# A change to a kernel

A Trainium2 kernel in raw Bass. Each change is traced through the code before it is run; then its result is given, and at the end why.

## The inputs

From the reference program:

~~~python
D_MODEL = 1024
BATCH = 1
SEQ = 256
DEPTH = 2
N_MIXERS = 2
N_RWKV_LAYERS = (DEPTH + 1) // 2
N_ATTN_LAYERS = DEPTH // 2
RMS_EPS = 1e-6
N_MOD = 6
RWKV_HEAD = 64
RWKV_HEADS = D_MODEL // RWKV_HEAD
D_DECAY_LORA = 64
D_AAA_LORA = 64
D_GATE_LORA = 128
RWKV_GN_EPS = 64e-5
N_DIRS = 2
N_SHIFT_MIX = 6
ATTN_GROUPS = ((128, 1), (512, 4), (2048, 16))
N_GROUPS = len(ATTN_GROUPS)
ATTN_HEADS = 8
ATTN_HEAD_DIM = D_MODEL // ATTN_HEADS
QKV_WIDTH = N_GROUPS * 3 * ATTN_HEADS * ATTN_HEAD_DIM
Q_BLOCK = 64
NEG_INF = -1e30
N_EXPERT_GROUPS = 4
EXPERTS_PER_GROUP = 8
TOP_K_INNER = 2
D_EXPERT = D_MODEL // 4
GRID_W = 64
CTX_LEN = 256
N_MIXERS_2 = 3
N_MOD_2 = 9
NORM_EPS = 1e-6
D_FF = 2816
FFT_GROUPS = 8
FFT_GROUP_W = D_MODEL // FFT_GROUPS
RET_HEADS = D_MODEL // 256
RET_DK = D_MODEL // RET_HEADS
RET_DV = 2 * RET_DK
RET_HK = RET_HEADS * RET_DK
RET_HV = RET_HEADS * RET_DV
RET_CHUNK = 128
ROPE_BASE = 10000.0
ROPE_FREQS = RET_DK // 4
S5_GROUP = 16
S5_STATE = 64
def setup_inputs(seed=0):
    out = dict(first_inputs(seed))
    for name, value in second_inputs(seed + 1).items():
        if name != "x":
            out[name + "_2"] = value
    return out
def setup_inputs(seed=0):
    import zlib
    import numpy as np
    out = dict(_drawn_inputs(seed))
    spreads = {}
    factors = {'norm_tm_g': 4.731,
     'rw_w1': 2.727,
     'rw_w2': 2.856,
     'rw_ln_w': 7.3,
     'rw_ln_b': 31.014,
     'moe_router_g_b': 34.595,
     'moe_router_e_b': 34.355,
     'final_g': 2.745,
     'norm_g_2': 5.314,
     'final_norm_g_2': 8.622,
     'norm_cm_g': 7.6}
    for name, (base, spread) in spreads.items():
        noise = np.random.default_rng([zlib.crc32(name.encode()), seed]).standard_normal(out[name].shape)
        drawn = base * np.exp(spread * noise) if base else spread * noise
        out[name] = jnp.asarray(drawn.astype(out[name].dtype))
    for name, factor in factors.items():
        out[name] = (out[name] * factor).astype(out[name].dtype)
    return out
~~~

## The kernel

This version passes the check below. Parts that the changes do not touch are left out, as marked.

~~~python
from contextlib import ExitStack
import itertools
import numpy as np
import concourse.bass as bass
from concourse import mybir
F = mybir.dt.float32
ALU = mybir.AluOpType
ACT = mybir.ActivationFunctionType
AX = mybir.AxisListType
R = mybir.dt.float32r
NS = 4
MORE = 10
SW = 2048
HW = 1024
# ... lines 15 to 137 left out
class Marks:
    def __init__(self, sem):
        self.sem, self.n, self.at, self.first = sem, 0, {}, True
    def up(self, key):
        self.n += 1
        self.note(key)
        return self.sem, 1
# ... lines 145 to 147 left out
    def of(self, key):
        if self.first:
            return self.sem, self.at.get(key, 1)
        return self.sem, self.at[key]
    def again(self):
        self.n, self.first = 0, False
class Waits:
    def __init__(self, e):
        self.e, self.seen = e, {}
    def wait_ge(self, sem, count):
        if count > self.seen.get(id(sem), 0):
            self.seen[id(sem)] = count
            self.e.wait_ge(sem, count)
class Counted:
    def then_inc(self, *a):
        return self
    def wait_ge(self, *a):
        return self
# ... lines 166 to 187 left out
    def dma_start(self, *a, **k):
        return self
    def indirect_dma_start(self, *a, **k):
        return self
class Banks:
# ... lines 193 to 197 left out
    def take(self, w, use, at=None):
# ... lines 199 to 204 left out
        for marks, key in self.ends.get(self.held.get(at), ()):
            w.wait_ge(*marks.of(key))
# ... lines 207 to 209 left out
    def of(self, use):
        return self.where[use]
    def emptied(self, use, marks, key):
        had = self.ends.setdefault(use, [])
        if (marks, key) not in had:
            had.append((marks, key))
class Stream:
    def __init__(self, net, name, specs, bufs, gate, prior):
        self.net, self.name, self.bufs, self.prior = net, name, bufs, prior
        self.chunks = []
        for pieces, width in specs:
            n = width // HW
            i = net.slot(pieces, width, net.wlo, (name, len(self.chunks) + n - 1), gate)
            gate = None
# ... lines 224 to 233 left out
    def act_to(self, e, w, to):
        net, nb = self.net, len(self.bufs)
        while self.na < min(len(self.chunks), to):
            n = self.na
            w.wait_ge(*net.landed(self.chunks[n][0]))
# ... lines 239 to 252 left out
        net, nb = self.net, len(self.bufs)
# ... lines 254 to 297 left out
class Norm:
    def __init__(self, net, name, T, xc, halves=(), early=False, parts=True, keep=None, at=None, view=lambda x: x,
                 c0=0, table=True, prior=None):
        self.net, self.name, self.T, self.xc, self.pooled = net, name, T, xc, False
        self.c0, self.table, self.prior = c0, table, prior
        self.view = view
        self.halves, self.early, self.parts, self.keep = halves, early, parts, keep
# ... lines 305 to 310 left out
        net = self.net
# ... lines 312 to 321 left out
        net, s = self.net, self.net.sqsum[:, self.c0:self.c0 + self.T]
# ... lines 323 to 330 left out
        net = self.net
# ... lines 332 to 360 left out
        net = self.net
# ... lines 362 to 366 left out
        net, r = self.net, self.root()
# ... lines 368 to 375 left out
        net, r = self.net, self.root()
# ... lines 377 to 394 left out
    def dve_with(self, e, w, ws, side):
        self.dve_gain(e, w)
        self.dve_root(e, w, ws)
        for n in range(self.n):
# ... lines 399 to 401 left out
            if n % 2:
                ws.dve_to(e, w, min(side, (n + 1) // 2 if len(self.halves) > 1 else 1 + n // 2))
# ... lines 404 to 406 left out
    def act_apply(self, e, w, n):
        net, (c, k) = self.net, divmod(n, len(self.halves))
        c0, g, mod, jsh, jsc, mj = self.halves[k]
        tmp, S = net.nt[n % 2], mod[:, jsh + c:jsh + c + 1]
        w.wait_ge(*net.vecs.of((self.name, "scaled", n)))
        if self.keep is not None:
# ... lines 413 to 417 left out
    def dve_gain(self, e, w):
        net = self.net
        for k, (c0, g, mod, jsh, jsc, mj) in enumerate(self.halves):
# ... lines 421 to 435 left out
    def dve_scaled(self, e, w, n):
        net, (c, k) = self.net, divmod(n, len(self.halves))
        c0, g, mod, jsh, jsc, mj = self.halves[k]
# ... lines 439 to 459 left out
    def dve_low(self, e, w, n):
        net = self.net
        c, k = n // len(self.halves), n % len(self.halves)
        c0, g, mod, jsh, jsc, mj = self.halves[k]
# ... lines 464 to 467 left out
    def ready(self, w, c=7):
        w.wait_ge(*self.net.vecs.of((self.name, "low", len(self.halves) * (c + 1) - 1)))
    def all_kept(self):
        return self.net.acts.of((self.name, "kept", self.n - 1))
class Halves:
    def __init__(self, first, second):
        self.first, self.second = first, second
# ... lines 475 to 516 left out
        first, second = self.both()
# ... lines 518 to 529 left out
        first, second = self.both()
# ... lines 531 to 539 left out
    def pe_start(self, e, w, net, ws, uses, join, square):
        first, second = self.both()
        wts, bs, done = [], [], [0] * len(uses)
        for k in range(8):
            for x, use in enumerate(uses):
# ... lines 545 to 565 left out
class Mods:
    JOBS = (("ada_w", 0, 6), ("ada_w", 1, 6), ("w_mod_2", 0, 9), ("w_mod_2", 1, 9))
    def __init__(self, net):
        self.net = net
        self.outs = [[net.modA[0]], [net.modA[1]], [net.modB[0], net.modC[0]], [net.modB[1], net.modC[1]]]
        self.bias = [net.vc("ada_b0", 0, 48), net.vc("ada_b1", 0, 48), net.vc("bmod0", 0, 72), net.vc("bmod1", 0, 72)]
        self.halves = [(j, 8 * cb + 4 * hf) for j, (_, _, n) in enumerate(self.JOBS) for cb in range(n) for hf in range(2)]
        self.specs = [[(self.JOBS[j][0], (self.JOBS[j][1],), 128 * (4 * kq + q), 128 * o + 256 * f, 256, 256 * q) for q in range(4)]
                      for j, o in self.halves for f in range(2) for kq in range(2)]
        self.halves = self.halves[:24]
        self.specs = self.specs[:4 * len(self.halves)]
        self.steps = 2 * len(self.halves)
    def at(self, i):
        if NM <= i < EARLY:
            return self.early[i - NM]
        return self.net.mring[:, (i % NM) * HW:(i % NM) * HW + HW]
    def landed(self, i):
        if i < EARLY:
            return self.net.s_early[i], 16
        return self.net.s_mring[i % NM], 16 * ((i - EARLY) // NM + 1)
    def act_columns(self, e, w):
        net = self.net
        w.wait_ge(*net.vecs.of("column room"))
        e.activation(net.cz[:, :, 0], net.vc("c", 0, 8), ACT.Silu).then_inc(*net.acts.up("silu"))
    def pe_step(self, e, w, s, at=None):
        net, n = self.net, s // 2
        if s % 2 == 0:
            j, _ = self.halves[n]
            b = net.banks.take(w, ("mod rows", n), at)
            w.wait_ge(*net.acts.of("silu"))
            for x in range(4):
                f, kq, i = x // 2, x % 2, 4 * n + x
                w.wait_ge(*self.landed(i))
# ... lines 599 to 609 left out
        net, n = self.net, s // 2
# ... lines 611 to 616 left out
    def dve_step(self, e, w, s):
        net, n = self.net, s // 2
        if s % 2:
            j, o = self.halves[n]
# ... lines 621 to 624 left out
            if n:
                w.wait_ge(*net.vecs.of(("mod half", n - 1)))
# ... lines 627 to 629 left out
            for v, out in enumerate(self.outs[j]):
                m = e.tensor_tensor(out[:, o:o + 4], sums[:, :, v], self.bias[j][:, o:o + 4], ALU.add)
            m.then_inc(*net.vecs.up(("mod half", n)))
# ... lines 633 to 639 left out
    def fetch(self, e, w, i):
        net = self.net
        if i >= len(self.specs):
            return
        if i >= EARLY:
            w.wait_ge(*net.sums.of("mods room"))
            w.wait_ge(*net.sums.of(("mod rows", i - NM if i >= EARLY + NM else i % NM)))
        e.dma_start(self.at(i), net.wmod[i]).then_inc(self.landed(i)[0], 16)
class Dots:
    def __init__(self, net, name, blocks, rooms, spreads, products, lag):
        self.net, self.name, self.rooms, self.spreads, self.products, self.lag = net, name, rooms, spreads, products, lag
        every = [(j, cb) for j, (_, _, n) in enumerate(Mods.JOBS) for cb in range(n)]
        self.chunks = [(b, every[b][0], 8 * every[b][1] + o) for b in blocks for o in range(8)]
        wanted = lambda j, o: 1 if j == 3 and o >= 40 else 2
        self.turns = [(i, v) for i, (_, j, o) in enumerate(self.chunks) for v in range(wanted(j, o))]
        self.steps = len(self.turns)
    def room(self, i):
        return self.rooms[i % len(self.rooms)]
    def landed(self, i):
        return self.net.s_dots[self.name, i % len(self.rooms)], 16 * (i // len(self.rooms) + 1)
    def key(self, *what):
        return ("dots", self.name) + what
    def last(self, s):
        return s + 1 == self.steps or self.turns[s + 1][0] != self.turns[s][0]
    def act_spread(self, e, w):
        net = self.net
        for v, spread in enumerate(self.spreads):
            w.wait_ge(net.s_spread[self.name], 16 * len(self.spreads))
            e.activation(spread, spread, ACT.Silu).then_inc(*net.acts.up(self.key("spread", v)))
    def dve_step(self, e, w, s):
        net, (i, v) = self.net, self.turns[s]
        b, j, o = self.chunks[i]
        outs = net.mods.outs[j]
        w.wait_ge(*self.landed(i))
# ... lines 674 to 676 left out
        e.scalar_tensor_tensor(out=self.products, in0=self.room(i), scalar=1.0, in1=self.spreads[v], op0=ALU.mult, op1=ALU.mult,
# ... lines 678 to 685 left out
    def pool_start(self, e, w):
        net = self.net
        for v, spread in enumerate(self.spreads):
# ... lines 689 to 694 left out
    def fetch(self, e, w, i):
        net = self.net
# ... lines 697 to 700 left out
        e.dma_start(self.room(i), net.wdot[8 * (self.chunks[0][0] - 12) + i]).then_inc(self.landed(i)[0], 16)
# ... lines 702 to 709 left out
                self.step(e, w, self.s, **kw)
                self.s += 1
    def until(self, e, w, blocks, **kw):
        while self.s < 4 * blocks:
            self.go(e, w, 1, **kw)
class Net:
    def __init__(self, nc, ctx, args):
        self.nc, self.args = nc, args
        sem = lambda n: ctx.enter_context(nc.semaphore(n))
        self.s_ring = [sem(f"s_ring{i}") for i in range(NS + MORE)]
        self.s_mring = [sem(f"s_mring{i}") for i in range(NM)]
        self.s_drawn = [sem(f"s_drawn{i}") for i in range(8)]
        self.s_early = [sem(f"s_early{i}") for i in range(EARLY)]
        self.s_vec, self.s_ones, self.s_x = sem("s_vec"), sem("s_ones"), sem("s_x")
        self.s_in, self.s_out, self.s_ctx = sem("s_in"), sem("s_out"), sem("s_ctx")
        self.s_fc, self.s_ac, self.s_rc, self.s_mc = sem("s_fc"), sem("s_ac"), sem("s_rc"), sem("s_mc")
        self.s_lw = [sem(f"s_lw{i}") for i in range(3)]
        self.s_dots = {(n, i): sem(f"s_{n}_dots{i}") for n in ("attn", "ffn") for i in range(3)}
        self.s_spread = {n: sem(f"s_{n}_spread") for n in ("attn", "ffn")}
        self.sums = Marks(sem("s_psum_written"))
        self.acts = Marks(sem("s_act_written"))
        self.vecs = Marks(sem("s_dve_written"))
        self.pools = Marks(sem("s_pool_written"))
        self.whi, self.wlo = Marks(sem("s_weights_high")), Marks(sem("s_weights_low"))
        self.marks = [self.sums, self.acts, self.vecs, self.pools, self.whi, self.wlo]
        self.banks = Banks()
        self.slots, self.specs, self.streams, self.stages = [], [], [], []
        self.base, self.n_t, self.top = 16512, 0, 0
        self.ps = ctx.enter_context(nc.psum_tensor("ps", [128, 8, 512], F))
        v3 = self.v3
        self.ring = self.take(NS * SW)
# ... lines 741 to 746 stand in the diff
        self.XW = v3(self.take(4096), 512)
        self.top += -self.top % 8
        o = self.top
        self.UW = v3(self.take(4096), 512)
        self.ULf = self.take(4096)
        self.top = o
# ... lines 753 to 755 left out
        self.mring = self.take(NM * HW)
        self.mrow = self.take(512)
        self.cz = self.take(512)[:, 0:256].rearrange("p (k v) -> p k v", k=8)
        self.mtail = self.take(HW, at=self.m_at + NM * HW)
# ... lines 760 to 772 left out
        quarter = [self.mring[:, HW * x:HW * x + HW] for x in range(4)]
# ... lines 774 to 777 left out
    def take(self, n, dt=F, at=None):
        if at is None:
# ... lines 780 to 802 left out
    def wbufs(self, nb, mods=True, T=256):
        pair = lambda: (self.rview(HW, 48 if T == 256 else 32), self.rview(HW, 48 if T == 256 else 32))
# ... lines 805 to 810 left out
    def stream(self, name, specs, bufs, gate=None, prior=None):
        self.streams.append(Stream(self, name, specs, bufs, gate, prior))
        return self.streams[-1]
    def slot(self, what, width, marks, key, gate=None):
        room = min(self.rooms, key=lambda x: self.turn[x])
        if isinstance(what, list):
            assert all(off + w <= width for *_, w, off in what)
            self.specs.append(what)
            what = ("chunk", len(self.specs) - 1)
        i = len(self.slots)
# ... lines 821 to 835 stand in the diff
        i, room = len(self.slots), NS + x
# ... lines 837 to 850 stand in the diff
    def begin(self, w, stage):
        if stage:
            w.wait_ge(*self.sums.of((stage - 1, "end")))
            w.wait_ge(*self.acts.of((stage - 1, "end")))
            w.wait_ge(*self.vecs.of((stage - 1, "end")))
            w.wait_ge(*self.pools.of((stage - 1, "end")))
            w.wait_ge(*self.whi.of((stage - 1, "end")))
            w.wait_ge(*self.wlo.of((stage - 1, "end")))
    def sp(self, e, w):
        a = self.args
        e.dma_start(self.vec, a["vec"]).then_inc(self.s_vec, 16)
        e.dma_start(self.cst[:, 0:256], a["cst"][:, 0:256]).then_inc(self.s_ones, 16)
        e.dma_start(self.XW[:, :, 0:256], a["x"]).then_inc(self.s_x, 16)
        for i in range(EARLY):
# ... lines 865 to 883 stand in the diff
    def again(self):
        for m in self.marks:
            m.again()
        self.restart()
    def restart(self):
        self.banks.again()
        mods = self.mods
# ... lines 891 to 898 left out
def in_turn(streams, delay):
    live, n = list(streams), 0
    while live:
        for g in list(live):
            if n < delay and g is live[-1]:
                continue
            if next(g, StopIteration) is StopIteration:
# ... lines 906 to 917 left out
class RwkvIn(Stage):
    SIDE = 5
    JOIN = (0, 1, 2, 4, 6)
    def __init__(self, net, i):
        self.net = net
        v3, f = net.v3, net.take
        net.top = net.arena
        net.r, net.k, net.v, net.kk = (v3(f(2048), 256) for _ in range(4))
        net.oacc = v3(f(2048), 256)
        net.wT, net.aT, net.kinv = f(256), f(256), f(256)
        net.gT = v3(f(512), 256)
        net.lw0 = f(1024)
        net.rw_at = net.top
# ... lines 931 to 933 left out
        net.mods.early = [x[:, HW * h:HW * h + HW] for x in flat for h in range(2)]
# ... lines 935 to 937 left out
        self.raw = [net.slot([(name, (0, z), 128 * q, 0, 64, 128 * q + 64 * z) for q in range(8) for z in range(2)], HW,
                             net.sums, ("rkv", 24 + x)) for x, name in enumerate(("rw_w1", "rw_a1"))]
        self.raw.append(net.slot([("rw_g1", (0, z), 128 * q, 0, 128, HW * z + 128 * q) for z in range(2) for q in range(8)], SW,
# ... lines 941 to 951 left out
        net, ws = self.net, self.ws
# ... lines 953 to 967 left out
    def pe(self, e, w):
        net, ws = self.net, self.ws
# ... lines 970 to 973 left out
        net.bg_pe.s = 8
# ... lines 975 to 987 left out
        net.sums.note("mods room")
# ... lines 989 to 995 left out
        for n in range(24, 28):
            j = min(n - 24, 2)
            b = net.banks.take(w, ("rkv", n))
            w.wait_ge(*net.landed(self.raw[j]))
            wt = net.ring_at(self.raw[j])[:, HW * (n // 27):HW * (n // 27) + HW]
# ... lines 1001 to 1005 left out
        net, o, c = self.net, 256 * (j % 2), slice(q * n, q * n + n)
# ... lines 1007 to 1011 left out
        net = self.net
# ... lines 1013 to 1015 left out
    def act(self, e, w):
        net, ws = self.net, self.ws
# ... lines 1018 to 1048 left out
        for x, (dst, fn) in enumerate(((net.wT, ACT.Tanh), (net.aT, ACT.Copy), (net.gT[:, 0, :], ACT.Sigmoid), (net.gT[:, 1, :], ACT.Sigmoid))):
            self.act_out(e, w, 24 + x, dst, fn)
    def dve_mix(self, e, w, j, q, n):
        net = self.net
# ... lines 1053 to 1060 left out
        net, o, c = self.net, 256 * (j % 2), slice(q * n, q * n + n)
# ... lines 1062 to 1064 left out
    def dve(self, e, w):
        net, ws = self.net, self.ws
        e.memset(net.cz, 0.0).then_inc(*net.vecs.up("column room"))
        e.memset(self.hp[:, :, 0:258:257], 0.0).then_inc(*net.vecs.up("shift room"))
# ... lines 1069 to 1072 left out
        w.wait_ge(*net.vecs.of("shift room"))
# ... lines 1074 to 1124 left out
        net = self.net
        net.stages[1].fetch(e, w, 0)
        net.bg_pool.until(e, w, 2)
class RwkvOut(Stage):
    def __init__(self, net, i):
        self.net = net
        net.top = net.rw_at
        self.ws = net.stream("rwkv_out", chunk_specs([("rw_w_o", (0,), o) for o in range(8)]), net.wbufs(3), gate=i)
    def pe(self, e, w):
        net, ws = self.net, self.ws
        net.banks.rot = list(range(8))
# ... lines 1136 to 1149 left out
        net, ws = self.net, self.ws
# ... lines 1151 to 1156 left out
        net, ws = self.net, self.ws
# ... lines 1158 to 1166 left out
class Moe(Stage):
# ... lines 1168 to 1170 left out
    def __init__(self, net, i, layer, following, ctx=None):
        self.net, self.l, self.following, self.ctx = net, layer, following, ctx
        v3, f = net.v3, net.take
        ended = net.top
        net.top = net.arena
# ... lines 1176 to 1214 left out
        for x in range(8):
            net.top += -net.top % 8
            early = net.top >= ended
            more.append(f(SW))
            net.more_room(x, more[x], x - 100 if early else len(net.slots) - 1 + x / 16, stage=i - 1 if early else i)
        for x in range(8, MORE):
            net.more_room(x, net.mring[:, SW * (x - 8):SW * (x - 7)], len(net.slots) + x, stage=i)
        first = sum(net.turn[NS + x] < 0 for x in range(4, 8))
# ... lines 1223 to 1226 left out
        for what, n, *more_of in self.turns():
            if what not in ("gate up", "down"):
                continue
            s = more_of[0] if more_of else 2
            for t, x in enumerate(self.blocks(n)):
                key = ("moe", layer, "weights", n, s)
                if near == first and self.router is None:
# ... lines 1234 to 1236 left out
                else:
                    self.w[n, t, s] = net.slot(("expert", 96 * layer + 3 * x + s), SW, net.sums, key)
                    near += 1
        net.fewer_rooms(range(4, MORE))
        self.mods_rooms = [net.freed[NS + x] for x in range(8, MORE)]
    def turns(self):
        out = []
        for j in range(5):
            A, O, B = 3 * j, 3 * j + 1, 3 * j + 2
            if j < 4:
                out += [("gate up", A, 0)]
            if j == 0:
                out += [("gather", 4, 0, 1), ("gather", 4, 1, 2)]
            if j < 4:
                out += [("gate up", O, 0)]
# ... lines 1252 to 1255 left out
            out += [("gate up", A, 1)]
# ... lines 1257 to 1260 left out
            out += [("turn", A, 0), ("gate up", O, 1), ("gate up", B, 0), ("turn", O, 3)]
            if j < 3:
                out += [("gather", j + 1, 0, 1), ("down", A), ("gather", j + 1, 1, 3), ("scatter", A), ("down", O), ("gate up", B, 1)]
# ... lines 1264 to 1267 left out
            pair = lambda what, x: [(what, x), (what, x + 1)] if self.ctx else []
            out += pair("square", 0) + [("down", A)] + pair("ctx", 0) + [("scatter", A)] + pair("square", 2) + [("down", O)]
            out += pair("ctx", 2) + [("gate up", B, 1)] + pair("square", 4) + [("scatter", O)] + pair("ctx", 4)
# ... lines 1271 to 1284 left out
    def up(self, marks, *key):
        return marks.up(("moe", self.l) + key)
    def of(self, marks, *key):
        return marks.of(("moe", self.l) + key)
# ... lines 1289 to 1292 left out
    def emptied(self, marks, done, *key):
        self.net.banks.emptied(("moe", self.l) + key, marks, ("moe", self.l) + done)
    def pe_gather(self, e, w, g, kk, at):
        net, G = self.net, self.G[g // 4]
# ... lines 1297 to 1304 left out
                e.matmul(out, self.Uth[:, i, f], G[:, i, :], start=(i == 0), stop=False)
                m = e.matmul(out, self.Utl[:, i, f], G[:, i, :], start=False, stop=(i == 1))
        m.then_inc(*self.up(net.sums, "gather", g, kk))
    def pe_gate_up(self, e, w, n, s):
        net, (g, y) = self.net, self.place(n)
        b = self.take(w, 3 if n % 3 == 1 else 0, "gate up", n) if s == 0 else self.bank("gate up", n)
        for k in range(4 * s, 4 * s + 4):
# ... lines 1312 to 1321 stand in the diff
        b = self.take(w, at, "turn", n)
        w.wait_ge(*self.of(net.vecs, "hidden", n))
        for q in range(2):
            m = e.transpose(net.ps[:, b, 128 * q:128 * q + r], self.h[0:r, 128 * q:128 * q + 128], net.c("ident")[0:r, 0:r])
        m.then_inc(*self.up(net.sums, "turn", n))
    def pe_down(self, e, w, n):
        net = self.net
        self.take(w, 1, "down", n, 0)
        self.take(w, 2, "down", n, 1)
        w.wait_ge(*self.of(net.acts, "turn", n))
# ... lines 1332 to 1341 stand in the diff
        w.wait_ge(*self.of(net.acts, "down high", p))
        w.wait_ge(*self.of(net.vecs, "slots", p))
        S = self.S[p % 3][r, :]
        for part in range(2):
            if part:
                w.wait_ge(*self.of(net.vecs, "down low", p))
            Y = (self.Yh, self.Yl)[part]
# ... lines 1349 to 1354 left out
    def pe_route(self, e, w):
        net = self.net
        b = self.take(w, 0, "router")
        w.wait_ge(*net.landed(self.router))
# ... lines 1359 to 1381 left out
    def pe_spread(self, e, w):
        net = self.net
        self.take(w, 5, "spread", 0)
        self.take(w, 6, "spread", 1)
        w.wait_ge(*self.of(net.vecs, "second gate"))
# ... lines 1387 to 1390 left out
    def pe(self, e, w):
        net = self.net
# ... lines 1393 to 1397 left out
        for what, n, *more in self.turns():
            if what == "gate up":
                self.pe_gate_up(e, w, n, *more)
            elif what == "gather":
                self.pe_gather(e, w, n, *more)
            elif what == "turn":
                self.pe_turn(e, w, n, *more)
            elif what == "down":
                self.pe_down(e, w, n)
            elif what == "scatter":
                self.pe_scatter(e, w, n)
            elif what == "ctx":
# ... lines 1410 to 1412 left out
    def act_gather(self, e, w, g, kk):
        net = self.net
        w.wait_ge(*self.of(net.sums, "gather", g, kk))
        if g % 4:
            w.wait_ge(*self.of(net.sums, "weights", self.members(g - 1)[1], kk // 2))
# ... lines 1418 to 1420 left out
    def act_silu(self, e, w, n):
        net, r = self.net, self.rows(n)
        w.wait_ge(*self.of(net.sums, "weights", n, 1))
        e.activation(self.sg[r, :], net.ps[r, self.bank("gate up", n), 0:256], ACT.Silu).then_inc(*self.up(net.acts, "silu", n))
    def act_turn(self, e, w, n):
        net, r = self.net, self.rows(n)
# ... lines 1427 to 1430 left out
    def act_down(self, e, w, n):
        net, r = self.net, self.rows(n)
        w.wait_ge(*self.of(net.sums, "weights", n, 2))
        e.activation(self.Yh[r, :], net.ps[r, 1:3, :], ACT.Copy).then_inc(*self.up(net.acts, "down high", n))
    def act(self, e, w):
        net = self.net
# ... lines 1437 to 1447 left out
        w.wait_ge(*self.of(net.vecs, "expert shifted"))
        e.activation(self.ed, self.ed, ACT.Exp).then_inc(*self.up(net.acts, "expert exp"))
# ... lines 1450 to 1455 left out
        for what, n, *more in self.turns():
            if what == "gate up" and more[0]:
                self.act_silu(e, w, n)
            elif what == "gather":
                self.act_gather(e, w, n, more[0])
            elif what == "turn":
                self.act_turn(e, w, n)
            elif what == "down":
                self.act_down(e, w, n)
            elif what == "square":
# ... lines 1466 to 1471 left out
        net = self.net
# ... lines 1473 to 1484 left out
    def dve_route(self, e, w):
        net = self.net
# ... lines 1487 to 1508 left out
        e.tensor_tensor(self.ed, self.v2, self.v1, ALU.subtract).then_inc(*self.up(net.vecs, "expert shifted"))
        both = self.both.rearrange("p (c i g e) -> p c i g e", c=2, i=2, g=4)
        for c, oh in enumerate((self.oh1, self.oh2)):
# ... lines 1512 to 1515 left out
        e.tensor_tensor(self.M, net.v3(self.both[:, 0:64], 32), net.v3(self.both[:, 64:128], 32), ALU.add).then_inc(
            *self.up(net.vecs, "chosen by half"))
        e.tensor_tensor(self.upM[:, 1, :], self.both[:, 0:32], self.both[:, 64:96], ALU.add)
        w.wait_ge(*self.of(net.vecs, "chosen by half"))
        e.tensor_tensor(self.upM[:, 2, :], self.M[:, 0, :], self.M[:, 1, :], ALU.add).then_inc(*self.up(net.vecs, "chosen"))
    def dve_gates(self, e, w):
        net = self.net
        w.wait_ge(*self.of(net.acts, "group exp"))
        e.tensor_reduce(self.pg, self.eg, AX.X, ALU.add).then_inc(*self.up(net.vecs, "group sum"))
        w.wait_ge(*self.of(net.acts, "expert exp"))
# ... lines 1526 to 1529 left out
        e.reciprocal(self.w1, self.w1).then_inc(*self.up(net.vecs, "first gate"))
        w.wait_ge(*self.of(net.vecs, "first gate"))
        e.tensor_tensor(self.w2, self.ed, self.w1, ALU.mult).then_inc(*self.up(net.vecs, "second gate"))
    def dve_choice(self, e, w, g):
        net, G = self.net, self.G[g // 4]
        if g % 4:
            w.wait_ge(*self.of(net.sums, "gather", g - 1, 3))
        for j, n in enumerate(self.members(g)):
# ... lines 1538 to 1562 left out
        net = self.net
# ... lines 1564 to 1568 left out
    def dve_places(self, e, w):
        net = self.net
# ... lines 1571 to 1595 left out
        e.tensor_tensor(self.D, self.pos, self.c("nearshift").unsqueeze(1).to_broadcast([128, 2, 32]), ALU.add).then_inc(
            *self.up(net.vecs, "near slots"))
        w.wait_ge(*self.of(net.vecs, "near slots"))
        e.tensor_tensor(self.D, self.D, self.far, ALU.add).then_inc(*self.up(net.vecs, "all slots"))
# ... lines 1600 to 1605 left out
        w.wait_ge(*self.of(net.vecs, "all slots"))
        D2 = self.D.rearrange("p i e -> p (i e)").unsqueeze(1).to_broadcast([128, 2, 64])
        e.tensor_tensor(net.v3(self.picked, 64), net.v3(self.both, 64), D2, ALU.mult).then_inc(*self.up(net.vecs, "own slots"))
        w.wait_ge(*self.of(net.vecs, "own slots"))
        e.tensor_reduce(self.V8[:, 0:4], net.v3(self.picked, 32), AX.X, ALU.add).then_inc(*self.up(net.vecs, "slot numbers"))
    def dve_slots(self, e, w, p):
        net, r = self.net, self.rows(p)
# ... lines 1613 to 1615 left out
        if p:
            w.wait_ge(*self.of(net.vecs, "slots", p - 1))
        e.scalar_tensor_tensor(out=self.A[r, :], in0=d1, scalar=sid, in1=g1, op0=ALU.is_equal, op1=ALU.mult).then_inc(
            *self.up(net.vecs, "slots first", p))
        e.scalar_tensor_tensor(out=self.B[r, :], in0=d2, scalar=sid, in1=g2, op0=ALU.is_equal, op1=ALU.mult).then_inc(
            *self.up(net.vecs, "slots second", p))
        w.wait_ge(*self.of(net.vecs, "slots second", p))
        e.tensor_tensor(self.A[r, :], self.A[r, :], self.B[r, :], ALU.add).then_inc(*self.up(net.vecs, "slot gates", p))
        w.wait_ge(*self.of(net.vecs, "slot gates", p))
        e.tensor_reduce(self.gs[r, p:p + 1], self.A[r, :], AX.X, ALU.add).then_inc(*self.up(net.vecs, "slot gate", p))
        if p > 2:
            w.wait_ge(*self.of(net.sums, "scatter", p - 3))
        e.tensor_scalar(self.S[p % 3][r, :], self.A[r, :], 0.0, None, ALU.is_gt).then_inc(*self.up(net.vecs, "slots", p))
    def dve_hidden(self, e, w, n):
        net, r = self.net, self.rows(n)
        w.wait_ge(*self.of(net.acts, "silu", n))
        w.wait_ge(*self.of(net.vecs, "slot gate", n))
        if n:
            w.wait_ge(*self.of(net.sums, "turn", n - 1))
        e.scalar_tensor_tensor(out=self.h[r, :], in0=self.sg[r, :], scalar=self.gs[r, n:n + 1],
                               in1=net.ps[r, self.bank("gate up", n), 256:512], op0=ALU.mult, op1=ALU.mult).then_inc(
            *self.up(net.vecs, "hidden", n))
        self.emptied(net.vecs, ("hidden", n), "gate up", n)
    def dve_down(self, e, w, n):
        net, r = self.net, self.rows(n)
# ... lines 1641 to 1648 left out
        net = self.net
# ... lines 1650 to 1677 left out
    def pool(self, e, w):
        net = self.net
# ... lines 1680 to 1684 left out
        if self.l == 0:
            for marks, key in self.mods_rooms:
                w.wait_ge(*marks.of(key))
            net.dots[0].pool_start(e, w)
    def pool_blocks(self, e, w):
        net = self.net
# ... lines 1691 to 1697 left out
        for n in range(self.QUADS):
            if self.ORDER[n] < 8:
                continue
            for s in range(3):
                for t in range(len(self.blocks(n))):
                    room, ap, _, _, (_, x, _), freed, _ = net.slots[self.w[n, t, s]]
                    if freed is not None:
                        w.wait_ge(*freed[0].of(freed[1]))
                    e.indirect_dma_start(ap, None, rows, bass.IndirectOffsetOnAxis(ap=self.ids[:, 3 * x + s:3 * x + s + 1], axis=0),
                                         bounds_check=12288 * self.l + 12287, oob_is_err=False).then_inc(net.s_drawn[room - NS], 16)
class RwkvCore(Stage):
    FRONT, INNER, BACK, PERIOD = (-2, -1, 0, 2, 3, 4, 5), range(6, 14), range(14, 32), 20
    def __init__(self, net, i):
        self.net = net
        net.top = net.rw_at
# ... lines 1713 to 1743 left out
        self.half = f(32)
# ... lines 1745 to 1770 left out
    def empty(self, name, p, z, marks, key, n=0):
        self.net.banks.emptied(("rc", name, p, z, n), marks, key)
    def pe(self, e, w):
        net, ps = self.net, self.net.ps
        net.banks.rot = list(range(8))
# ... lines 1776 to 1784 left out
        net, ps = self.net, self.net.ps
# ... lines 1786 to 1804 left out
        net, ps = self.net, self.net.ps
# ... lines 1806 to 1859 left out
    def pe_back(self, e, w, p, z, k):
        net, ps = self.net, self.net.ps
# ... lines 1862 to 1924 left out
        elif k == 13:
# ... lines 1926 to 1930 left out
            m.then_inc(*net.sums.up(("gate", p, z)))
# ... lines 1932 to 1937 left out
    def act(self, e, w):
        net = self.net
        w.wait_ge(*net.vecs.of("half biases"))
# ... lines 1941 to 1948 left out
    def act_front(self, e, w, p, z, k):
        net, ps, v3 = self.net, self.net.ps, self.net.v3
        j = 8 * z + p
        if k == 1:
# ... lines 1953 to 1956 left out
            else:
                w.wait_ge(*net.vecs.of(("decay room", z)))
            e.activation(self.upto(self.dec[z], z), v3(ps[:, b, 0:256], 64), ACT.Tanh, bias=self.half[:, j:j + 1], scale=0.5).then_inc(
                *net.acts.up(("decay", p, z)))
            e.activation(self.rate[z], ps[:, b, 256:512], ACT.Tanh, bias=self.half[:, 16 + j:17 + j], scale=0.5).then_inc(
# ... lines 1962 to 1974 left out
        net, ps = self.net, self.net.ps
# ... lines 1976 to 1985 left out
        net, ps = self.net, self.net.ps
# ... lines 1987 to 2030 left out
    def dve(self, e, w):
        net = self.net
        e.tensor_scalar(self.half, net.vc("w0", 0, 32), 0.5, None, ALU.mult).then_inc(*net.vecs.up("half biases"))
# ... lines 2034 to 2037 left out
        for z in range(2):
            e.memset(self.dec[z], 0.0).then_inc(*net.vecs.up(("decay room", z)))
# ... lines 2040 to 2052 left out
        net, ps, v3 = self.net, self.net.ps, self.net.v3
# ... lines 2054 to 2095 left out
        net, ps = self.net, self.net.ps
# ... lines 2097 to 2131 left out
    def dve_back(self, e, w, p, z, k):
        net, ps = self.net, self.net.ps
# ... lines 2134 to 2180 left out
        elif k == 16:
# ... lines 2182 to 2185 left out
            w.wait_ge(*net.sums.of(("gate", p, z)))
# ... lines 2187 to 2212 left out
    def fetch(self, e, w, p):
        net = self.net
        if p > 2:
            w.wait_ge(*net.sums.of(("gate", p - 3, 1)))
# ... lines 2217 to 2220 left out
        net = self.net
# ... lines 2222 to 2235 left out
        net = self.net
# ... lines 2237 to 2244 left out
        net = self.net
# ... lines 2246 to 2262 left out
class AttnIn(Stage):
    def __init__(self, net, i):
        self.net = net
        v3, f = net.v3, net.take
        net.top = net.arena
        net.q = [v3(f(2048), 256) for _ in range(3)]
        net.kk_ = [v3(f(2048), 256) for _ in range(3)]
        net.vt = [v3(f(2048), 1024) for _ in range(2)]
        net.att_at = net.top
# ... lines 2272 to 2278 left out
    def pe(self, e, w):
        net, ws = self.net, self.ws
        self.norm.pe(e, w)
        side_by_side(e, w, net, ws, self.norm, [("qk", 0, o) for o in range(3)], 256)
        for g in range(3):
# ... lines 2284 to 2294 left out
            for k in range(8):
# ... lines 2296 to 2303 left out
                if k < 7:
                    m.then_inc(*net.sums.up(("v", g, "chunk", k)))
                ws.used()
    def act(self, e, w):
        net, ws = self.net, self.ws
# ... lines 2309 to 2323 left out
        net, ws = self.net, self.ws
# ... lines 2325 to 2343 left out
        net = self.net
# ... lines 2345 to 2352 left out
        self.net = net
        f = net.take
        net.top = net.att_at
        self.after = lambda: net.stages[i + 1].ws
# ... lines 2357 to 2360 left out
        net = self.net
# ... lines 2362 to 2369 left out
        net = self.net
        return net.ps[:, net.banks.of(("score", n)), self.columns(g)]
    def pe_score(self, e, w, n):
        net, h, i = self.net, n // 2, n % 2
# ... lines 2374 to 2378 left out
        net = self.net
# ... lines 2380 to 2385 left out
        net, h, i = self.net, n // 2, n % 2
# ... lines 2387 to 2393 left out
        net = self.net
# ... lines 2395 to 2403 left out
        net = self.net
# ... lines 2405 to 2412 left out
        net = self.net
# ... lines 2414 to 2416 left out
        net = self.net
# ... lines 2418 to 2431 left out
        net = self.net
# ... lines 2433 to 2453 left out
        net, h, i, Sn = self.net, n // 2, n % 2, self.S[n % 3]
# ... lines 2455 to 2464 left out
        self.net = net
        net.top = net.arena
        self.ws = net.stream("attn_out", chunk_specs([("at_w_o", (0,), o) for o in range(8)]), net.wbufs(3))
    def pe(self, e, w):
        net, ws = self.net, self.ws
# ... lines 2470 to 2482 left out
        net, ws = self.net, self.ws
# ... lines 2484 to 2488 left out
        net, ws = self.net, self.ws
# ... lines 2490 to 2498 left out
    def __init__(self, net, i, g, following=None):
        self.net, self.g, self.following, self.after = net, g, following, lambda: net.stages[i + 1].ws
# ... lines 2501 to 2504 left out
        net = self.net
# ... lines 2506 to 2521 left out
        net = self.net
# ... lines 2523 to 2538 left out
class Ffn(Stage):
    UP, DOWN = 3.35, 2.45
    def __init__(self, net, i, li, j, T, early, following, first=False):
        self.net, self.li, self.j, self.T, self.following = net, li, j, T, following
        self.key = ("ffn", li, j)
        self.OPEN = T == 512
        v3, f = net.v3, net.take
        net.top = net.arena
# ... lines 2547 to 2549 left out
        self.first = first
        ng = net.vc("ng2", 8 * (3 * li + 2 * j), 8)
        halves = [(256 * y, ng, m, base, base + 8, self.mj) for y, m in enumerate(self.mods)]
# ... lines 2553 to 2564 left out
        self.after = lambda: net.stages[i + 1] if T == 512 else None
# ... lines 2566 to 2580 left out
    def pe(self, e, w):
        net, ws, T = self.net, self.ws, self.T
# ... lines 2583 to 2589 left out
        for ph in range(2):
# ... lines 2591 to 2602 left out
            for o in range(6 if ph and T == 512 else 8):
                use = self.key + ("down", ph, o)
                b = net.banks.take(w, use)
                for k in range(11):
# ... lines 2607 to 2613 left out
                    elif n % 8 == 0:
                        m.then_inc(*net.sums.up(use + ("weights", k)))
# ... lines 2616 to 2621 left out
    def pe_tail(self, e, w, wt):
        net, ws = self.net, self.ws
        wts, chunk = {8: wt}, {8: ws.npe - 1}
        for y in range(2):
            a = 256 * y
            for o in (6, 7):
                use = self.key + ("down", 1, o, y)
                b = net.banks.take(w, use)
                for k in range(11):
# ... lines 2631 to 2636 left out
                    elif y and q == 7:
                        m.then_inc(*net.sums.up(use + ("weights", k)))
# ... lines 2639 to 2643 left out
        net, ws, T = self.net, self.ws, self.T
# ... lines 2645 to 2697 left out
    def dve(self, e, w):
        net, ws, T = self.net, self.ws, self.T
# ... lines 2700 to 2709 left out
        for ph in range(2):
# ... lines 2711 to 2727 left out
            for o in range(8):
# ... lines 2729 to 2737 left out
                for y in range(T // 256):
                    w.wait_ge(*net.vecs.of(self.key + ("half gate", y)))
# ... lines 2740 to 2748 left out
        net, a = self.net, 256 * y
# ... lines 2750 to 2762 left out
        net = self.net
# ... lines 2764 to 2778 left out
        self.net, self.following = net, following
        self.after = lambda: net.stages[i + 1]
        v3, f = net.v3, net.take
        net.top = net.arena
# ... lines 2783 to 2796 left out
        net = self.net
# ... lines 2798 to 2803 left out
        net, (y, g) = self.net, divmod(u, 8)
# ... lines 2805 to 2811 left out
        net = self.net
# ... lines 2813 to 2821 left out
        net, ws = self.net, self.ws
# ... lines 2823 to 2845 left out
        net, a, use = self.net, 256 * y, ("fo", o, y)
# ... lines 2847 to 2855 left out
        net, ws = self.net, self.ws
# ... lines 2857 to 2931 left out
class RetIn(Stage):
# ... lines 2933 to 2975 left out
    def pe(self, e, w):
# ... lines 2977 to 2992 left out
        for hc in range(2):
            bs = []
            for k in range(8):
# ... lines 2996 to 3003 left out
                if k < 7:
                    m.then_inc(*net.sums.up(("rv", hc, "chunk", k)))
# ... lines 3006 to 3236 left out
class RetOut(Stage):
# ... lines 3238 to 3250 left out
    def pe(self, e, w):
# ... lines 3252 to 3261 left out
        for o in range(8):
            b = net.banks.take(w, ("ro", o))
            for hf in range(2):
# ... lines 3265 to 3269 left out
                m.then_inc(*net.sums.up(("ro", o) if hf else ("ro half", o)))
# ... lines 3271 to 3466 left out
~~~

## The check

Each version is built for the chip and then run in the instruction-level simulator with its race detector on. The run must end, and the outputs must be finite and agree with the reference within bounds. A version can fail by a data race, a semaphore race, a deadlock, NaN or inf, wrong values, a read of memory that it has not written, or a refusal by the build. The simulator fills memory that was never written with NaN and refuses most reads of bytes that still belong to an earlier tile. The race detector takes semaphore waits and drains, with what follows from them, as order. Queue order serves between TensorE's matmuls and transposes, except in the row-tile case below; on another engine it does not order a compute instruction's write after an earlier compute instruction's read, whatever the distance. It also counts as data races, when nothing orders them, two engines on one PSUM bank and 32-partition quadrant, reads included; two matmuls from different row tiles of one tiling mode into one bank and quadrant; and two Pool instructions in which different Q7 cores both read or both write the same 16 partitions, the cores being counted from each operand's start partition. A wait on an engine's compute instruction covers its earlier compute instructions. Most reads of SBUF or PSUM bytes last written under another tensor's name are refused, padding included.

## Change 1, to the kernel above

~~~diff
--- before.py
+++ after.py
@@ -741,6 +741,7 @@
         self.rooms = {x: self.ring[:, SW * x:SW * x + SW] for x in range(NS)}
         self.turn, self.filled, self.freed, self.gates = [x - NS for x in range(NS)] + [0] * MORE, [0] * (NS + MORE), {}, {}
         self.drawn = [0] * 8
+        self.first_half, self.half_freed = {}, {}
         self.cst = self.take(NC_)
         self.vec = self.take(NV)
         self.rows = self.take(80)
@@ -821,15 +822,20 @@
         if room in self.gates:
             gate = self.gates.pop(room)
         self.slots.append((room, self.rooms[room], self.filled[room], width, what, self.freed.get(room), gate))
+        self.half_freed[i] = self.first_half.get(room, self.freed.get(room))
         self.turn[room] = i
-        self.filled[room] += 1
+        self.filled[room] += 2 if what[0] == "expert" else 1
         self.freed[room] = (marks, key)
+        self.first_half.pop(room, None)
+        if what[0] == "expert":
+            self.first_half[room] = (marks, key + ("half",))
         return i
     def more_room(self, x, ap, turn, stage=None, key=None):
         room = NS + x
         self.rooms[room], self.turn[room] = ap, turn
         if stage is not None:
             self.gates[room] = stage
+        self.first_half.pop(room, None)
         if key is not None:
             self.freed[room] = (self.sums, key)
     def drawn_slot(self, x, ap, what, marks, key):
@@ -837,14 +843,17 @@
         self.slots.append((room, ap, self.drawn[x], SW, what, self.freed.get(room), None))
         self.drawn[x] += 1
         self.freed[room] = (marks, key)
+        self.first_half.pop(room, None)
         return i
     def fewer_rooms(self, which):
         for x in which:
             del self.rooms[NS + x]
     def ring_at(self, i):
         return self.slots[i][1]
-    def landed(self, i):
+    def landed(self, i, half=1):
         room, _, n, _, what, *_ = self.slots[i]
+        if what[0] == "expert":
+            n += half
         if what[0] == "block":
             return self.s_drawn[room - NS], 16 * (n + 1)
         return self.s_ring[room], 16 * (n + 1)
@@ -865,19 +874,24 @@
             self.mods.fetch(e, w, i)
         e.dma_start(self.cst[:, 256:NC_], a["cst"][:, 256:NC_]).then_inc(self.s_in, 16)
         e.dma_start(self.rows, a["rows"]).then_inc(self.s_in, 16)
-        for room, ap, n, width, what, freed, gate in self.slots:
+        for i, (room, ap, n, width, what, freed, gate) in enumerate(self.slots):
             if what[0] == "block":
                 continue
             if gate is not None:
                 self.begin(w, gate)
+            if what[0] == "expert":
+                first = self.half_freed[i]
+                if first is not None:
+                    marks, key = first
+                    w.wait_ge(*marks.of(key))
+                e.dma_start(ap[:, 0:HW], self.wexp[what[1], :, 0:HW]).then_inc(self.s_ring[room], 16)
             if freed is not None:
                 marks, key = freed
                 w.wait_ge(*marks.of(key))
-            if what[0] == "chunk":
-                src = self.wall[what[1], :, 0:width]
+            if what[0] == "expert":
+                e.dma_start(ap[:, HW:SW], self.wexp[what[1], :, HW:SW]).then_inc(self.s_ring[room], 16)
             else:
-                src = self.wexp[what[1]]
-            e.dma_start(ap[:, 0:width], src).then_inc(self.s_ring[room], 16)
+                e.dma_start(ap[:, 0:width], self.wall[what[1], :, 0:width]).then_inc(self.s_ring[room], 16)
         self.begin(w, len(self.stages))
         e.dma_start(a["out"], self.XW[:, :, 0:256]).then_inc(self.s_out, 16)
         w.wait_ge(self.s_out, 16)
@@ -1312,10 +1326,12 @@
             if k % 2 == 0:
                 w.wait_ge(*self.of(net.acts, "gather", g, k // 2))
             for t in range(len(self.blocks(n))):
-                w.wait_ge(*net.landed(self.w[n, t, s]))
+                w.wait_ge(*net.landed(self.w[n, t, s], k % 4 // 2))
                 c = 128 * y + 32 * t
                 m = e.matmul(net.ps[32 * t:32 * t + 32, b, :], self.Ug[g // 4][:, k, c:c + 32],
                              net.ring_at(self.w[n, t, s])[:, 512 * (k % 4):512 * (k % 4) + 512], start=(k == 0), stop=(k == 7))
+            if k % 4 == 1:
+                m.then_inc(*self.up(net.sums, "weights", n, s, "half"))
         m.then_inc(*self.up(net.sums, "weights", n, s))
     def pe_turn(self, e, w, n, at):
         net, r = self.net, 32 * len(self.blocks(n))
@@ -1332,10 +1348,12 @@
         for q in range(2):
             for hf in range(2):
                 for t in range(len(self.blocks(n))):
-                    w.wait_ge(*net.landed(self.w[n, t, 2]))
+                    w.wait_ge(*net.landed(self.w[n, t, 2], q))
                     o = 1024 * q + 512 * hf
                     m = e.matmul(net.ps[32 * t:32 * t + 32, 1 + hf, :], self.hT[n % 2][:, 128 * q + 32 * t:128 * q + 32 * t + 32],
                                  net.ring_at(self.w[n, t, 2])[:, o:o + 512], start=(q == 0), stop=(q == 1))
+            if q == 0:
+                m.then_inc(*self.up(net.sums, "weights", n, 2, "half"))
         m.then_inc(*self.up(net.sums, "weights", n, 2))
     def pe_scatter(self, e, w, p):
         net, r = self.net, self.rows(p)
~~~

### Trace

1. The hunks in order.
- Hunk 1: adds dicts `first_half`, `half_freed`.
- Hunk 2, `slot`: records `half_freed[i]`, adds 2 to `filled[room]` for an "expert" slot, stores the key `key + ("half",)`. `more_room` pops `first_half[room]`.
- Hunk 3: `drawn_slot` pops `first_half[room]`. `landed(i, half=1)` adds `half` to `n` for experts; touches the counts on `s_ring[room]`.
- Hunk 4, `sp`: an expert slot becomes two DMAs, columns 0:1024 and 1024:2048, both `.then_inc(self.s_ring[room], 16)`; the first after a wait on `half_freed[i]`, the second after a wait on `freed`.
- Hunk 5, `pe_gate_up`: waits `landed(..., k % 4 // 2)`, adds an increment of `sums` at `k % 4 == 1`.
- Hunk 6, `pe_down`: waits `landed(..., q)`, adds an increment of `sums` at `q == 0`.

2. Counts on `s_ring[room]`. The slot tuple holds `filled[room]` before the addition. Take a room with `filled` = 0. Expert slot a: n = 0, half 0 waits for 16, half 1 waits for 32, `filled` becomes 2. Expert slot b in the same room: n = 2, waits 48 and 64. A chunk after b: n = 4, one DMA, wait 80. The totals match the number of DMAs at every trip, including the last. "block" slots ignore `half` and keep `s_drawn`. No count is unreachable.

3. Columns against halves. In `pe_gate_up` with s = 0, k runs 0 to 3: k = 0, 1 read columns 0:512 and 512:1024 with half 0; k = 2, 3 read 1024:1536 and 1536:2048 with half 1. For s = 1, k = 4 to 7 gives the same through `k % 4`. In `pe_down`, q = 0 gives o = 0, 512, and q = 1 gives o = 1024, 1536. The readers ask for the half that they read. Both DMAs are fp32 `[128, 1024]` slices issued from SP, with shapes equal on both sides.

4. The "half" key. `slot` receives `("moe", layer, "weights", n, s)` and appends "half". `self.up(net.sums, "weights", n, s, "half")` builds `("moe", self.l, "weights", n, s, "half")`, and `pe_down` uses s = 2. The keys agree, so `marks.of` finds them. The increment rides on the last matmul over t at k = 1 or 5, or the last of q = 0, hf = 1. The Trainium skill, "TensorE: Matmul & The Clock Gate", states that matmuls end in program order, so that increment covers all reads of columns 0:1024 for every t. It is a different matmul from the one at k = 3, 7 or q = 1, so no instruction gets two increments.

5. Can the first DMA overwrite live data? With an expert as previous tenant, SP waits for its "half" mark and then writes 0:1024 only. With a chunk as previous tenant, `first_half` was popped and `half_freed[i]` falls back to `self.freed.get(room)`, read before `freed[room]` is replaced. After `more_room` or `drawn_slot` the pop forces the same fallback. The second DMA still waits on `freed`, the old condition. A chunk following an expert waits on the full key. Against a room's previous tenant, the write-after-read side is closed by `w.wait_ge(*marks.of(key))` in each branch.

6. Is the half-0 wait met only by the first DMA? The SP stream for slot a, in a room's first use, is:
`e.dma_start(ap[:, 0:HW], ...).then_inc(self.s_ring[room], 16)`
`if freed is not None: ... w.wait_ge(*marks.of(key))`
`e.dma_start(ap[:, HW:SW], ...).then_inc(self.s_ring[room], 16)`
The only wait between the two DMAs is on `sums`, for the previous tenant's matmuls. Nothing waits on `s_ring[room]` before the second issue. Where `freed` is None, or equals `first` (previous tenant a chunk), `Waits` drops the repeat and the two DMAs are issued back to back. The rooms x = 8, 9 are given by `more_room(..., stage=i)` with no key, so in the first `Moe` they are of this kind. TensorE then waits `s_ring[room] >= 16`.

7. What does 16 mean there? The Trainium skill, "DMA: Bandwidth & Descriptors", states that a DMA's 16 comes as separate +1 writes from engines that finish independently, that completion is not FIFO per issuing engine, and that with two DMAs in flight on one semaphore the later one's early completions can fill the earlier one's count. So 16 can be 10 from the first DMA and 6 from the second, while partitions of columns 0:1024 have not landed. The wait at k = 0 and at q = 0 can be met by different increments. This is a semaphore race, and the matmul's read of `ring_at(...)[:, 0:512]` behind it is unordered as a consequence.

8. Does the steady state escape it? Slot b follows expert a in the room. The first DMA of b issues after ("weights", a, "half"), the second after ("weights", a). The full mark of a follows TensorE's wait for 32, so both DMAs of a are complete before b's second. It says nothing about b's first, which can still be in flight. The wait for 48 can be met by a mix of b's two DMAs. The fault holds in the steady state too.

9. A second ambiguity? b's first DMA issues after a's "half" mark, at which point TensorE has waited only for 16. a's second DMA may still be in flight. The wait for 32 (half 1 of a) can then be filled by b's first DMA, if SP reaches slot b that early; other rooms' slots lie between in SP's order, so this depends on their waits. It is the same class of fault. Before the change a room's DMA issued only after `freed`, which followed the wait for the previous DMA's full count, so one DMA was in flight per semaphore.

10. Deadlock? SP's new wait is on a mark that TensorE raises earlier than the full mark it already waited for at that slot. TensorE's waits need the slot's own DMAs, those of the room's earlier slots, and SP's passing the waits ahead of them, and SP takes the slots in the same order as before. No cycle is added. The extra `sums` increments shift the counts, and `Marks.of` gives the recorded values after `again()`.

11. Other readers. `net.landed(self.router)` and other callers use the default half = 1, the full count for an expert slot; the lines that build the router's slot are left out. `pool_blocks` unpacks the unchanged slot tuple. No SBUF or PSUM space is added, and no block of waits is removed.

12. Weighing. Counts, keys, columns and room reuse are consistent, and the build has nothing new to refuse. The fault is two DMAs in flight on `s_ring[room]` with a wait at the intermediate value 16·(n+1). It is present by structure in layer 0, on any schedule. The wait comes before the matmul read that depends on it, so the semaphore race is expected first, and a data race on the first half of the room is the second possibility.

Verdict before the run: it fails with a semaphore race (chance of passing: 6 in 100).

### Result

The version failed with a semaphore race.

~~~text
SemaphoreRace: PE (I-6026) waits for semaphore $100 s_ring0 >= 96, which can be met by SP (I-30600) (incremented it to 96) and also by SP (I-30601) (incremented it to 112): on hardware the wait may pass after either.
~~~

## Trying a fix

Step 7 found it: PE (I-6026) wants s_ring0 at 96, the first half; SP's I-30600 makes 96 and I-30601, the second half, 112. Each half needs its own semaphore per room and count; that also removes step 9's mixture.

~~~diff
--- before.py
+++ after.py
@@ -742,5 +742,7 @@
         self.turn, self.filled, self.freed, self.gates = [x - NS for x in range(NS)] + [0] * MORE, [0] * (NS + MORE), {}, {}
         self.drawn = [0] * 8
-        self.first_half, self.half_freed = {}, {}
+        self.first_half, self.half_freed, self.second_at = {}, {}, {}
+        self.second_filled = [0] * (NS + MORE)
+        self.s_second = [sem(f"s_second{i}") for i in range(NS + MORE)]
         self.cst = self.take(NC_)
         self.vec = self.take(NV)
@@ -825,9 +827,11 @@
         self.half_freed[i] = self.first_half.get(room, self.freed.get(room))
         self.turn[room] = i
-        self.filled[room] += 2 if what[0] == "expert" else 1
+        self.filled[room] += 1
         self.freed[room] = (marks, key)
         self.first_half.pop(room, None)
         if what[0] == "expert":
             self.first_half[room] = (marks, key + ("half",))
+            self.second_filled[room] += 1
+            self.second_at[i] = self.second_filled[room]
         return i
     def more_room(self, x, ap, turn, stage=None, key=None):
@@ -853,6 +857,6 @@
     def landed(self, i, half=1):
         room, _, n, _, what, *_ = self.slots[i]
-        if what[0] == "expert":
-            n += half
+        if what[0] == "expert" and half:
+            return self.s_second[room], 16 * self.second_at[i]
         if what[0] == "block":
             return self.s_drawn[room - NS], 16 * (n + 1)
@@ -890,5 +894,5 @@
                 w.wait_ge(*marks.of(key))
             if what[0] == "expert":
-                e.dma_start(ap[:, HW:SW], self.wexp[what[1], :, HW:SW]).then_inc(self.s_ring[room], 16)
+                e.dma_start(ap[:, HW:SW], self.wexp[what[1], :, HW:SW]).then_inc(self.s_second[room], 16)
             else:
                 e.dma_start(ap[:, 0:width], self.wall[what[1], :, 0:width]).then_inc(self.s_ring[room], 16)
~~~

On s_ring each increment now follows TensorE's wait for the previous one, through the "half" mark or the full mark; on s_second through the full mark. The counts advance by one per slot and per expert. New risks are NS + MORE = 14 more semaphores, whose present total rests on left-out constants, and an unseen use of filled. Both look small. Chance of passing: 87 in 100.

The patched version passed the check.

The run confirms the split of the counts and that the 14 added semaphores fit; it did not run on a chip. The patch cures the fault and keeps the early first half, giving up only semaphores. "TensorE's wait" is too narrow in the forecast: a `Stream` slot's `freed` mark is in `net.wlo`, and `act_to` also waits for `landed`. Which halves I-30600 and I-30601 are is likely, not printed.

## Why change 1 failed

The rule is in the Trainium skill, "DMA: Bandwidth & Descriptors": a later DMA in flight on the same semaphore can fill an earlier one's count. Before the change, a room's single DMA issued only after `freed`, behind the wait for the previous full count. On a chip the matmul could read stale data: that page reports stale partitions observed on trn2 from this sharing, though this kernel was not run on a chip.

The trace in hindsight. One sentence of step 8 is false: TensorE's wait for 32 does not prove that both DMAs of slot a are complete, because b's first DMA can fill that count, as step 9 itself shows. The conclusion of step 8 that the steady state does not escape the fault stands. Steps 6 and 7 decided it. Read as a half-0 wait, the message gives n = 5 in room 0, so an odd number of single DMAs came first; the pair is likely one slot's halves. Step 9's second ambiguity is likely not the one reported and is absent from the patched version, where the half-1 wait is on `s_second` and the next slot's first DMA counts on `s_ring`. Step 11 rested on left-out lines for the router's slot. The result settles that the build accepts the change and that the semaphore race is reported before any data race.

To carry over. When one DMA is split in two so that a reader can start on the first part, check whether both parts increment the same semaphore while in flight together. A wait at the intermediate count then does not prove that the first part has landed. Give each part its own semaphore and count, or order the second part's DMA after that wait or after the first part's completion; the second way gives up having both parts in flight together.
